# A change to a kernel

A Trainium2 kernel in raw Bass. Each change is traced through the code before it is run; then its result is given, and at the end why.

## The inputs

From the reference program:

~~~python
D_MODEL = 1024
BATCH = 1
SEQ = 512
DEPTH = 1
DEC_BATCH = 1
DEC_SEQ = 32
PAST_LEN = 256
CHUNK = 64
POOL_WIDTH = 512
POOL_GROUPS = 4
POOL_GROUP_DIM = POOL_WIDTH // POOL_GROUPS
POOL_WINDOWS = (2, 4, 8, 16)
POOL_STATE = max(POOL_WINDOWS) - 1
SB_HEADS = 8
SB_HEAD_DIM = 64
SB_WIDTH = SB_HEADS * SB_HEAD_DIM
Q_BLOCK = 128
D_FF = 4 * D_MODEL
PLE_DIM = 256
IN_WIDTH = POOL_WIDTH + 3 * SB_WIDTH + 2 * D_MODEL
EPS = 1e-6
kernel_name = "stickbreak_pool_hybrid_step"
_drawn_inputs = setup_inputs
def setup_inputs(seed: int = 0) -> dict:
    key = jax.random.key(seed)
    ks = jax.random.split(key, 24)
    f32 = jnp.float32
    def nrm(k, shape, scale):
        return jax.random.normal(k, shape, f32) * scale
    return {
        "x_prompt": nrm(ks[0], (BATCH, SEQ, D_MODEL), 1.0),
        "x_sample": nrm(ks[1], (DEC_BATCH, DEC_SEQ, D_MODEL), 1.0),
        "cache_k": nrm(ks[2], (DEPTH, DEC_BATCH, PAST_LEN, SB_HEADS, SB_HEAD_DIM), 1.0),
        "cache_v": nrm(ks[3], (DEPTH, DEC_BATCH, PAST_LEN, SB_HEADS, SB_HEAD_DIM), 1.0),
        "state_pool": nrm(ks[4], (DEPTH, DEC_BATCH, POOL_STATE, POOL_WIDTH), 1.0),
        "p_prompt": nrm(ks[5], (DEPTH, BATCH, SEQ, PLE_DIM), 1.0),
        "p_sample": nrm(ks[6], (DEPTH, DEC_BATCH, DEC_SEQ, PLE_DIM), 1.0),
        "g_mix": 1.0 + nrm(ks[7], (DEPTH, D_MODEL), 0.05),
        "w_in": nrm(ks[8], (DEPTH, D_MODEL, IN_WIDTH), D_MODEL ** -0.5),
        "b_gate": nrm(ks[9], (DEPTH, 2 * D_MODEL), 0.1),
        "w_pool_grp": nrm(ks[10], (DEPTH, POOL_GROUPS, POOL_GROUP_DIM, POOL_GROUP_DIM), POOL_GROUP_DIM ** -0.5),
        "pool_scale": 1.0 + nrm(ks[11], (DEPTH, POOL_WIDTH), 0.1),
        "w_pool_up": nrm(ks[12], (DEPTH, POOL_WIDTH, D_MODEL), POOL_WIDTH ** -0.5),
        "w_sb_up": nrm(ks[13], (DEPTH, SB_WIDTH, D_MODEL), SB_WIDTH ** -0.5),
        "w_out": nrm(ks[14], (DEPTH, D_MODEL, D_MODEL), D_MODEL ** -0.5),
        "g_mlp": 1.0 + nrm(ks[15], (DEPTH, D_MODEL), 0.05),
        "w_up": nrm(ks[16], (DEPTH, D_MODEL, D_FF), D_MODEL ** -0.5),
        "w_down": nrm(ks[17], (DEPTH, D_FF, D_MODEL), D_FF ** -0.5),
        "g_ple": 1.0 + nrm(ks[18], (DEPTH, D_MODEL), 0.05),
        "w_ple_gate": nrm(ks[19], (DEPTH, D_MODEL, D_MODEL), D_MODEL ** -0.5),
        "w_ple_proj": nrm(ks[20], (DEPTH, PLE_DIM, D_MODEL), PLE_DIM ** -0.5),
        "g_final": 1.0 + nrm(ks[21], (D_MODEL,), 0.05),
    }
def setup_inputs(seed=0):
    import zlib
    import numpy as np
    out = dict(_drawn_inputs(seed))
    spreads = {}
    factors = {'b_gate': 2.691, 'g_ple': 23.213}
    for name, (base, spread) in spreads.items():
        noise = np.random.default_rng([zlib.crc32(name.encode()), seed]).standard_normal(out[name].shape)
        drawn = base * np.exp(spread * noise) if base else spread * noise
        out[name] = __import__('jax').numpy.asarray(drawn.astype(out[name].dtype))
    for name, factor in factors.items():
        out[name] = (out[name] * factor).astype(out[name].dtype)
    return out
~~~

## The kernel

This version passes the check below. Parts that the changes do not touch are left out, as marked.

~~~python
from contextlib import ExitStack
import numpy as np
import concourse.bass as bass
from concourse import mybir
ALU = mybir.AluOpType
ACT = mybir.ActivationFunctionType
F32 = mybir.dt.float32
F32R = mybir.dt.float32r
P = 128
D_MODEL = 1024
SEQ = 512
DEC = 32
PAST = 256
TOK = SEQ + DEC
HALF = TOK // 2
HEADS = 8
DH = 64
PAIRS = HEADS * DH // P
GROUPS = 4
WINDOWS = (2, 4, 8, 16)
STATE = max(WINDOWS) - 1
D_FF = 4 * D_MODEL
PLE = 256
EPS = 1e-6
# ... lines 25 to 30 stand in the diff
CHUNKS = D_FF // D_MODEL
MLP_PER = 2 * KT
T_PLE = T_MLP + CHUNKS * MLP_PER
N_TILES = T_PLE + KT
W_RING = 4
# ... lines 36 to 44 stand in the diff
N_STAT2 = N_MLP + CHUNKS * MLP_PER + 1
N_PLE = N_STAT2
# ... lines 47 to 55 left out
PADW = STATE + SEQ + STATE + DEC
U_PROMPT = STATE
U_STATE = STATE + SEQ
U_SAMPLE = U_STATE + STATE
LOG_EXP = "natural_log_exp_and_others"
SIGMOID = "sigmoid_and_others"
# ... lines 62 to 84 left out
def hybrid_step_kernel(nc, w_tiles, x_t, p_t, ck_t, cv, state_t, w_grp, w_ple, vecs,
                       y_t, k_t, v_t, pool_t):
    ctx = ExitStack()
    with ctx:
        def sb(name, shape, dt=F32):
            return ctx.enter_context(nc.sbuf_tensor(name, shape, dt))
        def sem(name):
            return ctx.enter_context(nc.semaphore(name))
        raw = sb("raw", [P, RAW_RING, D_MODEL])
        w_hi = sb("w_hi", [P, W_RING, KT, P], F32R)
        w_lo = sb("w_lo", [P, W_RING, KT, P], F32R)
        a_hi = sb("a_hi", [P, KT * TOK], F32R)
        a_lo = sb("a_lo", [P, KT * TOK], F32R)
        b_hi = sb("b_hi", [P, KT * TOK], F32R)
        b_lo = sb("b_lo", [P, KT * TOK], F32R)
        xt = sb("xt", [P, KT, TOK])
        gates = sb("gates", [P, 2 * KT, TOK])
        rn = sb("rn", [P, TOK])
        ev = sb("ev", [P, 3, 576])
        upad = sb("upad", [P, GROUPS, PADW])
        ysb = sb("ysb", [P, PAIRS, TOK])
        work = sb("work", [P, Z_COLS])
        ckt = sb("ckt", [P, PAIRS, PAST])
        cvn = sb("cvn", [P, PAST // P, HEADS * DH])
        qbd = sb("qbd", [P, PAIRS, 2 * DEC])
        kst = sb("kst", [P, PAIRS, DEC])
        vst = sb("vst", [P, PAIRS, DEC])
        ident = sb("ident", [P, P])
        negtri = sb("negtri", [P, P], F32R)
# ... lines 114 to 120 stand in the diff
            vec[:, 4 * KT:6 * KT], vec[:, 6 * KT:6 * KT + GROUPS])
        def halves(ap):
            return ap.rearrange("p (a c) -> p a c", a=2)
        def cols(buf, k, lo=0, hi=TOK):
            return buf[:, k * TOK + lo:k * TOK + hi]
        def result(n):
            s = result_slot(n)
            return psum[:, 2 * s:2 * s + 2, 0:HALF]
        def pair_result(j, i):
            return result(j if isinstance(i, int) and i == 0 else S1_PER + j)
# ... lines 131 to 134 left out
        zs2_ps = psum[0:DEC, 5, 0:ZS]
        os_ps = psum[:, 6, 0:ZS]
# ... lines 137 to 144 stand in the diff
        acc = work[:, 0:TOK]
        var = work[:, TOK:2 * TOK]
        p_raw = gates[:, 0:2, :]
        wp_raw = gates[:, 2:6, 0:SEQ]
        pr_of, wp_of = 0, 2 * TOK
        taken = sem("taken")
        x_in = [sem(f"x_in{k}") for k in range(KT)]
        vec_in = sem("vec_in")
        grp_in = sem("grp_in")
# ... lines 154 to 159 stand in the diff
        full = sem("full")
        const_made = sem("const_made")
# ... lines 162 to 167 stand in the diff
        var_done = sem("var_done")
        log_done = sem("log_done")
# ... lines 170 to 191 left out
        mean_done = sem("mean_done")
        mhi_done = sem("mhi_done")
        mlo_done = sem("mlo_done")
# ... lines 195 to 198 left out
        sig_done = sem("sig_done")
# ... lines 200 to 208 left out
        psig_done = sem("psig_done")
        fin_done = sem("fin_done")
# ... lines 211 to 222 stand in the diff
                    sp.dma_start(raw[:, s, :], w_tiles[r * RAW_RING + s, :, :]).then_inc(raw_in[s], 16)
            for k in range(KT):
                sp.wait_ge(fin_done, k + 1)
                sp.dma_start(y_t[k, :, :], xt[:, k, :]).then_inc(out_done, 16)
            sp.wait_ge(out_done, 16 * KT)
        @block.gpsimd
        def _(pool):
# ... lines 230 to 232 left out
            for n in range(STATE + 1):
                pool.memset(invc[:, n:n + 1], 1.0 / (n + 1)).then_inc(const_made, 1)
            pool.memset(qbd[:, :, :], 0.0).then_inc(const_made, 1)
            pool.memset(upad[:, :, 0:STATE], 0.0).then_inc(const_made, 1)
            pool.wait_ge(base_made, 3)
            pool.affine_select(out=ident[:, :], in_=ident[:, :], compare_op=ALU.not_equal, fill=1.0,
                               base=0, pattern=[[-1, P]], channel_multiplier=1).then_inc(const_made, 1)
# ... lines 240 to 245 stand in the diff
                    pool.affine_select(out=d, in_=d, compare_op=ALU.is_gt, fill=0.0,
                                       base=0, pattern=[[1, P]], channel_multiplier=-1).then_inc(done, 1)
# ... lines 248 to 273 stand in the diff
                               ACT.Copy).then_inc(whi_done, 1)
            def input_hi(k, g):
                act.activation(cols(a_hi, k), xt[:, k, :], ACT.Copy, scale=g[:, k:k + 1]).then_inc(xhi_done, 1)
            def square(k, n0):
                if k >= 2:
                    act.wait_ge(sq_added, n0 + k - 1)
                act.activation(ev[:, 1 + k % 2, 0:TOK], xt[:, k, :], ACT.Square).then_inc(sq_done, 1)
            def root(nth):
                act.activation(ev[:, 1, 0:TOK], var, ACT.Ln).then_inc(log_done, 1)
                act.wait_ge(log_done, nth)
# ... lines 284 to 299 stand in the diff
            act.wait_ge(var_done, 1)
            root(1)
# ... lines 302 to 309 left out
            def stick_hi(hh, i):
                g = 2 * i + hh
                act.wait_ge(spm_done, g * QB + QB)
                act.activation(b_hi[:, SOF:SOF + Z_COLS], work[:, :], ACT.Copy).then_inc(shi_done, 1)
            def prob(hh, i):
                g = 2 * i + hh
                act.wait_ge(c_done, g + 1)
                act.activation(work[:, :], z_ps, ACT.Exp).then_inc(prob_done, 1)
            def prob_hi(hh, i):
                g = 2 * i + hh
                act.wait_ge(pm_done, g * QB + QB)
# ... lines 321 to 341 stand in the diff
                act.wait_ge(taken, 3 + i * S1_PER)
                act.dma_start(v_t[i, :, :], ev[:, 2, 0:TOK]).then_inc(kv_out[1], 16)
# ... lines 344 to 390 stand in the diff
            act.activation(work_s2, zs2_ps, ACT.Abs).then_inc(act_own, 1)
            act.wait_ge(act_own, 2 * HEADS + 2)
            act.activation(work_s, work_s, ACT.Exp, scale=-1.0).then_inc(act_own, 1)
            act.activation(work_s2, work_s2, ACT.Exp, scale=-1.0).then_inc(act_own, 1)
# ... lines 395 to 413 stand in the diff
                act.wait_ge(mix_done, m + 1)
                act.activation(cols(b_hi, m), gates[:, m, :], ACT.Copy).then_inc(bhi_done, 1)
            tables(LOG_EXP)
# ... lines 417 to 419 left out
            for m in range(KT):
                split(T_OUT + m + AHEAD)
                act.wait_ge(taken, N_OUT + m + 1)
# ... lines 423 to 465 left out
            for s in kv_out:
                act.wait_ge(s, 16 * PAIRS)
        @block.tensor
        def _(pe):
            def product(out, hi, lo, rhi, rlo, first, last, check=True):
                pe.matmul(out, hi, rhi, start=first, stop=False, skip_group_check=True)
                pe.matmul(out, hi, rlo, start=False, stop=False, skip_group_check=True)
                return pe.matmul(out, lo, rhi, start=False, stop=last, skip_group_check=True)
            def take(n, i=0, per=0):
# ... lines 475 to 484 stand in the diff
                                  start=(q == 0), stop=False, skip_group_check=True)
                    for h in range(2):
                        pe.matmul(base[:, h, :], w_hi[:, s, wk, :], cols(lo, k, h * HALF, (h + 1) * HALF),
                                  start=False, stop=False, skip_group_check=True)
                    for h in range(2):
                        mm = pe.matmul(base[:, h, :], w_lo[:, s, wk, :],
                                       cols(hi, k, h * HALF, (h + 1) * HALF),
                                       start=False, stop=(q == len(ks) - 1), skip_group_check=True)
                return mm
            def weights(t, i=0, per=0):
                pe.wait_ge(wlo_done, t + 1 + i * per)
# ... lines 496 to 505 stand in the diff
                    mm = pe.matmul(out[:, h, :], negone[:, :].bitcast(F32), acc[:, h * HALF:(h + 1) * HALF],
# ... lines 507 to 518 left out
            def sums(hh, i):
                g = 2 * i + hh
                pe.wait_ge(slo_done, g + 1)
                for b in range(QB):
                    for c in range(b, QB):
                        lhs = negtri if c == b else negone
                        z = z_ps[:, Z_OFF[b] + P * (c - b):Z_OFF[b] + Z_LEN[b]]
                        for part in (b_hi, b_lo):
                            mm = pe.matmul(z, lhs[:, :], part[:, SOF + Z_OFF[c]:SOF + Z_OFF[c] + Z_LEN[c]],
                                           start=False, stop=(c == QB - 1), skip_group_check=True)
                mm.then_inc(c_done, 1)
            def outputs(hh, i):
                g = 2 * i + hh
                pe.wait_ge(plo_done, g + 1)
                if hh == 0:
                    pe.wait_ge(vlo_done, i + 1)
                else:
                    pe.wait_ge(y_done, g)
                for b in range(QB):
                    vs = slice(VOF + P * b, VOF + P * (b + 1))
                    ps = slice(SOF + Z_OFF[b], SOF + Z_OFF[b] + Z_LEN[b])
                    mm = product(o_ps[:, P * b:SEQ], b_hi[:, vs], b_lo[:, vs], b_hi[:, ps], b_lo[:, ps],
                                 b == 0, b == QB - 1)
                mm.then_inc(o_done, 1)
# ... lines 543 to 549 left out
            def group(g):
# ... lines 551 to 554 left out
                pe.wait_ge(mlo_done, g + 1)
                wg = slice(GOF + g * P, GOF + (g + 1) * P)
                hi, lo = mean_part(0, g), mean_part(1, g)
# ... lines 558 to 560 left out
                mm.then_inc(full, 1)
            def pool_part(m):
# ... lines 563 to 601 stand in the diff
            pair(PAIRS - 1)
            for g in range(GROUPS):
# ... lines 604 to 609 stand in the diff
                for p in range(PAIRS):
                    pe.matmul(zs_ps[:, b * ZS + p * 2 * DEC:b * ZS + (p + 1) * 2 * DEC],
# ... lines 612 to 617 left out
            take(N_VS)
# ... lines 619 to 626 stand in the diff
                z = zs_ps[:, b * ZS:(b + 1) * ZS]
                pe.matmul(z, tri, work[:, b * ZS:(b + 1) * ZS], start=False, stop=False, skip_group_check=True)
                if b == 0:
                    pe.matmul(z, one, work[:, ZS:2 * ZS], start=False, stop=False, skip_group_check=True)
# ... lines 631 to 638 stand in the diff
                o = os_ps[:, p * 2 * DEC:(p + 1) * 2 * DEC]
                q = slice(p * 2 * DEC, (p + 1) * 2 * DEC)
                for b in range(2):
                    pe.matmul(o, cvn[:, b, P * p:P * (p + 1)], work[:, b * ZS:(b + 1) * ZS][:, q],
                              start=(b == 0), stop=False, skip_group_check=True)
# ... lines 644 to 650 stand in the diff
                weights(t)
# ... lines 652 to 654 left out
                dense(result(n), t % W_RING, [(k, m % 2 * 4 + k) for k in range(4)], A).then_inc(full, 1)
# ... lines 656 to 661 left out
            def mlp(c, j):
# ... lines 663 to 668 left out
                ready = None
                if isinstance(c, int) and c == 0 and j == 0:
                    ready = lambda k: (xlo_done, KT + k + 1)
                if j == KT:
                    ready = lambda k: (hlo_done, c * KT + (k + 1))
# ... lines 674 to 707 left out
        def _(dve):
            own = [0]
            def link(ins):
                own[0] += 1
                ins.then_inc(dve_own, 1)
                dve.wait_ge(dve_own, own[0])
            def split(t, i=0, per=0):
                s = t % W_RING
                dve.wait_ge(whi_done, t + 1 + i * per)
                dve.tensor_tensor(w_lo[:, s, :, :].rearrange("p k c -> p (k c)"), raw[:, t % RAW_RING, :],
                                  w_hi[:, s, :, :].rearrange("p k c -> p (k c)"), ALU.subtract).then_inc(wlo_done, 1)
            def input_lo(k, g, n0):
                dve.wait_ge(xhi_done, n0 + k + 1)
# ... lines 721 to 727 stand in the diff
                else:
                    dve.wait_ge(sq_added, n0 + k)
                    dve.tensor_tensor(acc, acc, e, ALU.add).then_inc(sq_added, 1)
            def embeddings_lo():
                dve.wait_ge(pt_done, 2)
                dve.tensor_tensor(b_lo[:, pr_of:pr_of + 2 * TOK].rearrange("p (k t) -> p k t", k=2), p_raw,
                                  b_hi[:, pr_of:pr_of + 2 * TOK].rearrange("p (k t) -> p k t", k=2),
                                  ALU.subtract).then_inc(ptlo_done, 1)
                dve.tensor_tensor(b_lo[:, wp_of:wp_of + 4 * SEQ].rearrange("p (k t) -> p k t", k=4), wp_raw,
                                  b_hi[:, wp_of:wp_of + 4 * SEQ].rearrange("p (k t) -> p k t", k=4),
                                  ALU.subtract).then_inc(ptlo_done, 1)
            def inverse_rms(sums, nth, signal):
                dve.tensor_scalar(halves(var), sums, -1.0 / D_MODEL, EPS, ALU.mult, ALU.add).then_inc(signal, 1)
# ... lines 741 to 743 left out
                link(dve.tensor_tensor(t, t, var, ALU.mult))
                link(dve.scalar_tensor_tensor(out=rn[:, :], in0=t, scalar=1.5, in1=r, op0=ALU.add, op1=ALU.mult))
# ... lines 746 to 760 stand in the diff
            split(3)
            dve.wait_ge(stat0, 1)
            inverse_rms(psum[:, 6:8, 0:HALF], 1, var_done)
            def stick(hh, i):
                g = 2 * i + hh
                dve.wait_ge(ln_done, g + 1)
                dve.scalar_tensor_tensor(out=work[:, :], in0=z_ps, scalar=0.0, in1=work[:, :],
                                         op0=ALU.max, op1=ALU.add).then_inc(sp_done, 1)
            def stick_lo(hh, i):
                dve.wait_ge(shi_done, 2 * i + hh + 1)
                dve.tensor_tensor(b_lo[:, SOF:SOF + Z_COLS], work[:, :], b_hi[:, SOF:SOF + Z_COLS],
                                  ALU.subtract).then_inc(slo_done, 1)
            def prob_lo(hh, i):
                dve.wait_ge(phi_done, 2 * i + hh + 1)
                dve.tensor_tensor(b_lo[:, SOF:SOF + Z_COLS], work[:, :], b_hi[:, SOF:SOF + Z_COLS],
                                  ALU.subtract).then_inc(plo_done, 1)
            def head_out(hh, i):
                r = slice(DH * hh, DH * hh + DH)
                dve.wait_ge(o_done, 2 * i + hh + 1)
                dve.tensor_copy(ysb[r, i, 0:SEQ], o_ps[r, :]).then_inc(y_done, 1)
            def gate(jj, i):
                j = 4 + jj
# ... lines 783 to 808 stand in the diff
                dve.scalar_tensor_tensor(out=halves(cols(a_lo, PAIRS + g)), in0=result(N_GRP + g),
                                         scalar=pscale[:, g:g + 1], in1=halves(cols(a_hi, PAIRS + g)),
                                         op0=ALU.mult, op1=ALU.subtract).then_inc(taken, 1)
            def pair(i):
                first = isinstance(i, int) and i == 0
                last = isinstance(i, int) and i == PAIRS - 1
# ... lines 815 to 821 stand in the diff
                dve.wait_ge(taken, 1 + i * S1_PER)
                for h in range(2):
                    r = slice(DH * h, DH * (h + 1))
                    dve.tensor_copy(qbd[r, i, DEC * h:DEC * (h + 1)], q[r, SEQ:TOK])
# ... lines 826 to 833 stand in the diff
                normed(1, k, i, S1_PER, pair_result(1, i)).then_inc(taken, 1)
                dve.wait_ge(taken, 2 + i * S1_PER)
                dve.tensor_copy(kst[:, i, :], k[:, SEQ:TOK])
                dve.wait_ge(qkhi_done, 2 * i + 2)
                dve.tensor_tensor(b_lo[:, KOF:KOF + TOK], k, b_hi[:, KOF:KOF + TOK], ALU.subtract)\
# ... lines 839 to 849 stand in the diff
                u = upad[:, i, :]
                dve.tensor_tensor(u[:, U_PROMPT:U_PROMPT + HALF], pair_result(3, i)[:, 0, :], rn[:, 0:HALF], ALU.mult)
                dve.tensor_tensor(u[:, U_PROMPT + HALF:U_STATE], pair_result(3, i)[:, 1, 0:SEQ - HALF],
                                  rn[:, HALF:SEQ], ALU.mult)
                dve.tensor_tensor(u[:, U_SAMPLE:PADW], pair_result(3, i)[:, 1, SEQ - HALF:HALF],
                                  rn[:, SEQ:TOK], ALU.mult).then_inc(taken, 1)
# ... lines 856 to 862 left out
                split(AHEAD + 4, i, S1_PER)
# ... lines 864 to 894 stand in the diff
            pair(PAIRS - 1)
            ah = a_hi[:, 0:PAIRS * TOK].rearrange("p (k t) -> p k t", k=PAIRS)
            al = a_lo[:, 0:PAIRS * TOK].rearrange("p (k t) -> p k t", k=PAIRS)
            def heads_lo(nth, c):
                dve.wait_ge(ybhi_done, nth)
                dve.tensor_tensor(al[:, :, c], ysb[:, :, c], ah[:, :, c], ALU.subtract).then_inc(yblo_done, 1)
            def gated(n, g, nth):
                dve.wait_ge(sig_done, nth)
                dve.wait_ge(full, n + 1)
                dve.tensor_tensor(halves(gates[:, g, :]), result(n), halves(gates[:, g, :]), ALU.mult)\
# ... lines 905 to 928 stand in the diff
                o = os_ps.rearrange("p (k q) -> p k q", k=PAIRS)
                dve.tensor_copy(ysb[r, :, SEQ:TOK], o[r, :, DEC * h:DEC * (h + 1)]).then_inc(y_done, 1)
# ... lines 931 to 937 stand in the diff
                gated(N_ATT + m, KT + m, KT + m + 1)
                dve.wait_ge(taken, N_ATT + m + 1)
# ... lines 940 to 944 left out
            def add_residual(n, m, i=0, per=0):
                dve.wait_ge(full, n + 1 + i * per)
# ... lines 947 to 1003 left out
def kernel(x_prompt, x_sample, cache_k, cache_v, state_pool, p_prompt, p_sample,
# ... lines 1005 to 1036 left out
        "w_tiles": np.stack(tiles),
# ... lines 1038 to 1048 left out
    ins = [nc.dram_tensor(n, a.shape, F32, kind="ExternalInput").ap() for n, a in arrays.items()]
# ... lines 1050 to 1059 left out
~~~

## The check

Each version is built for the chip and then run in the instruction-level simulator with its race detector on. The run must end, and the outputs must be finite and agree with the reference within bounds. A version can fail by a data race, a semaphore race, a deadlock, NaN or inf, wrong values, a read of memory that it has not written, or a refusal by the build. The simulator fills memory that was never written with NaN and refuses most reads of bytes that still belong to an earlier tile.

## Change 1, to the kernel above

~~~diff
--- before.py
+++ after.py
@@ -25,6 +25,7 @@
 KT = D_MODEL // P
 QB = SEQ // P
 S1_PER = 8
+POOL_SQUARES = KT // 2
 T_MIX = PAIRS * S1_PER
 T_OUT = T_MIX + KT
 T_MLP = T_OUT + KT
@@ -36,9 +37,9 @@
 RAW_RING = 2
 AHEAD = W_RING - 1
 N_GRP = T_MIX
-N_VS = N_GRP + GROUPS + 2
-N_POOL = [N_GRP + GROUPS + m + (m >= 2) for m in range(KT)]
-N_ATT = N_VS + KT - 1
+N_VS = N_GRP + GROUPS + KT // 2
+N_POOL = [N_GRP + GROUPS + m + (m >= KT // 2) for m in range(KT)]
+N_ATT = N_GRP + GROUPS + KT + 1
 N_OUT = N_ATT + KT
 N_STAT1 = N_OUT + KT + 1
 N_MLP = N_STAT1
@@ -114,7 +115,7 @@
         negone = sb("negone", [P, P], F32R)
         vec = sb("vec", [P, 4 * KT + 2 * KT + GROUPS])
         invc = sb("invc", [P, STATE + 1])
-        mean3 = [sb("mean3_hi", [P, TOK], F32R), sb("mean3_lo", [P, TOK], F32R)]
+        mean0 = [sb("mean0_hi", [P, TOK], F32R), sb("mean0_lo", [P, TOK], F32R)]
         psum = ctx.enter_context(nc.psum_tensor("psum", [P, 8, 512], F32))
         g_mix, g_mlp, g_ple, g_fin, bgate, pscale = (
             vec[:, 0:KT], vec[:, KT:2 * KT], vec[:, 2 * KT:3 * KT], vec[:, 3 * KT:4 * KT],
@@ -137,8 +138,10 @@
         QOF, KOF, VOF, SOF, GOF = 0, TOK, 2 * TOK, 2 * TOK + SEQ, KT * TOK - GROUPS * P
         MOF = SOF + Z_COLS
         assert MOF + TOK <= GOF
+        gates_flat = gates[:, :, :].rearrange("p k t -> p (k t)")
+        window = [gates_flat[:, 2 * KT * TOK - n * PADW:][:, 0:PADW] for n in (1, 2)]
         def mean_part(part, g):
-            return mean3[part][:, :] if g == 3 else (b_hi, b_lo)[part][:, (MOF, QOF, KOF)[g]:][:, 0:TOK]
+            return mean0[part][:, :] if g == 0 else (b_hi, b_lo)[part][:, (QOF, KOF, MOF)[g - 1]:][:, 0:TOK]
         work_s = work[:, 0:2 * ZS]
         work_s2 = work[0:DEC, 2 * ZS:3 * ZS]
         vsn = work[0:DEC, 3 * ZS:3 * ZS + HEADS * DH]
@@ -154,6 +157,9 @@
         past_in = sem("past_in")
         state_in = sem("state_in")
         ple_in = sem("ple_in")
+        half_in = sem("half_in")
+        half_hi_done = sem("half_hi_done")
+        half_lo_done = sem("half_lo_done")
         raw_in = [sem(f"raw_in{s}") for s in range(RAW_RING)]
         whi_done = sem("whi_done")
         wlo_done = sem("wlo_done")
@@ -162,6 +168,7 @@
         base_made = sem("base_made")
         xhi_done = sem("xhi_done")
         xlo_done = sem("xlo_done")
+        pool_own = sem("pool_own")
         sq_done = sem("sq_done")
         sq_added = sem("sq_added")
         stat0 = sem("stat0")
@@ -211,12 +218,19 @@
         out_done = sem("out_done")
         pool_out = sem("pool_out")
         block = ctx.enter_context(nc.Block())
+        N_CONST = STATE + 1 + 5
         @block.sync
         def _(sp):
-            for k in range(KT):
-                sp.dma_start(xt[:, k, :], x_t[k, :, :]).then_inc(x_in[k], 16)
-                if k < RAW_RING:
-                    sp.dma_start(raw[:, k, :], w_tiles[k, :, :]).then_inc(raw_in[k], 16)
+            first = (("w", 0), ("x", 0), ("x", 1), ("w", 1), ("x", 2), ("x", 3), ("x", 4), ("w", 2), ("x", 5),
+                     ("x", 6), ("x", 7))
+            for what, n in first:
+                if what == "x":
+                    sp.dma_start(xt[:, n, :], x_t[n, :, :]).then_inc(x_in[n], 16)
+                elif n < 2:
+                    part = slice(n * D_MODEL // 2, (n + 1) * D_MODEL // 2)
+                    sp.dma_start(raw[:, 0, part], w_tiles[0, :, part]).then_inc(half_in, 16)
+                else:
+                    sp.dma_start(raw[:, 1, :], w_tiles[1, :, :]).then_inc(raw_in[1], 16)
             with sp.Fori(1, N_TILES // RAW_RING) as r:
                 for s in range(RAW_RING):
                     sp.wait_ge(wlo_done, r * RAW_RING + (s - RAW_RING + 1))
@@ -240,6 +254,44 @@
             pool.affine_select(out=negtri[:, :], in_=work[:, 0:P], compare_op=ALU.is_ge, fill=0.0,
                                base=0, pattern=[[-1, P]], channel_multiplier=1).then_inc(const_made, 1)
             pool.tensor_copy(negone[:, :], work[:, P:2 * P]).then_inc(const_made, 1)
+            pool_own_count = [0]
+            def link(ins):
+                pool_own_count[0] += 1
+                ins.then_inc(pool_own, 1)
+                pool.wait_ge(pool_own, pool_own_count[0])
+            pool.wait_ge(const_made, N_CONST)
+            for k in range(POOL_SQUARES):
+                x, e = xt[:, k, :], ev[:, 1 + k % 2, 0:TOK]
+                pool.wait_ge(x_in[k], 16)
+                if k == 0:
+                    pool.tensor_tensor(acc, x, x, ALU.mult).then_inc(sq_added, 1)
+                else:
+                    link(pool.tensor_tensor(e, x, x, ALU.mult))
+                    pool.wait_ge(sq_added, k)
+                    pool.tensor_tensor(acc, acc, e, ALU.add).then_inc(sq_added, 1)
+            def window_sums(g):
+                pool.wait_ge(taken, 4 + g * S1_PER)
+                if g == 0:
+                    pool.wait_ge(state_in, 16)
+                u = upad[:, g, :]
+                pool.dma_start(pool_t[0, :, g, :], u[:, U_STATE - STATE:U_STATE]).then_inc(pool_out, 16)
+                pool.dma_start(pool_t[1, :, g, :], u[:, PADW - STATE:PADW]).then_inc(pool_out, 16)
+                src, lo, reach = u, 0, 1
+                for level in range(WINDOWS[g].bit_length() - 1):
+                    dst = window[level % 2]
+                    link(pool.tensor_tensor(dst[:, lo + reach:PADW], src[:, lo + reach:PADW],
+                                            src[:, lo:PADW - reach], ALU.add))
+                    src, lo, reach = dst, lo + reach, 2 * reach
+                return src
+            def window_mean(g, src):
+                w, u = WINDOWS[g], upad[:, g, :]
+                early = src[:, U_PROMPT:U_PROMPT + w]
+                full_sum, mean = src[:, U_PROMPT + w:PADW], src[:, U_PROMPT:PADW]
+                pool.tensor_scalar(full_sum, full_sum, 1.0 / w, None, ALU.mult)
+                link(pool.tensor_tensor(early, early, invc[:, 0:w], ALU.mult))
+                pool.wait_ge(pool_out, 32 * (g + 1))
+                pool.tensor_tensor(u[:, U_PROMPT:PADW], mean, u[:, U_PROMPT:PADW], ALU.subtract)\
+                    .then_inc(mean_done, 1)
             def mask_diagonals(done):
                 for b in range(QB):
                     d = work[:, Z_OFF[b]:Z_OFF[b] + P]
@@ -248,26 +300,27 @@
             for g in range(HEADS):
                 pool.wait_ge(sp_done, g + 1)
                 mask_diagonals(spm_done)
+                if g % 2 == 0:
+                    sums = window_sums(g // 2)
+                if g == HEADS - 2:
+                    window_mean(g // 2, sums)
                 pool.wait_ge(prob_done, g + 1)
                 mask_diagonals(pm_done)
+                if g % 2 == 0 and g != HEADS - 2:
+                    window_mean(g // 2, sums)
             new = work_s2.rearrange("p (h q) -> p h q", h=HEADS)
             for ready, done in ((sp_done, spm_done), (prob_done, pm_done)):
                 pool.wait_ge(ready, HEADS + 1)
                 pool.affine_select(out=new, in_=new, compare_op=ALU.is_gt, fill=0.0,
                                    base=0, pattern=[[0, HEADS], [1, DEC]], channel_multiplier=-1).then_inc(done, 1)
-        N_CONST = STATE + 1 + 5
         @block.scalar
         def _(act):
             act.dma_start(vec[:, :], vecs).then_inc(vec_in, 16)
-            act.dma_start(ev[:, 0, 0:GROUPS * P], w_grp).then_inc(grp_in, 16)
-            act.dma_start(ckt[:, :, :], ck_t).then_inc(past_in, 16)
-            act.dma_start(cvn[:, :, :], cv).then_inc(past_in, 16)
-            act.dma_start(upad[:, :, U_STATE:U_SAMPLE], state_t).then_inc(state_in, 16)
             def split(t, i=0, per=0, left=None):
                 if left is None:
                     left = results_by(t - W_RING)
                 s = t % W_RING
-                act.wait_ge(raw_in[t % RAW_RING], 16 * (t // RAW_RING + 1) + i * (16 * per // RAW_RING))
+                act.wait_ge(raw_in[t % RAW_RING], 16 * (t // RAW_RING + t % RAW_RING) + i * (16 * per // RAW_RING))
                 if left:
                     act.wait_ge(full, left + i * per)
                 act.activation(w_hi[:, s, :, :].rearrange("p k c -> p (k c)"), raw[:, t % RAW_RING, :],
@@ -284,16 +337,27 @@
                 act.activation(ev[:, 1, 0:TOK], ev[:, 1, 0:TOK], ACT.Exp, scale=-0.5).then_inc(root_done, 1)
             def tables(name):
                 act.preload_act_table_set(name)
+            def half(n, done):
+                part = slice(n * D_MODEL // 2, (n + 1) * D_MODEL // 2)
+                act.wait_ge(half_in, 16 * (n + 1))
+                act.activation(w_hi[:, 0, :, :].rearrange("p k c -> p (k c)")[:, part], raw[:, 0, part],
+                               ACT.Copy).then_inc(done, 1)
             tables(LOG_EXP)
-            split(0)
+            half(0, half_hi_done)
             act.wait_ge(vec_in, 16)
             for k in range(KT):
                 act.wait_ge(x_in[k], 16)
                 input_hi(k, g_mix)
-                if k in (3, 7):
-                    split(1 if k == 3 else 2)
-            for k in range(KT):
+                if k == 1:
+                    half(1, whi_done)
+                if k == 4:
+                    split(1)
+            act.dma_start(ev[:, 0, 0:GROUPS * P], w_grp).then_inc(grp_in, 16)
+            act.dma_start(upad[:, :, U_STATE:U_SAMPLE], state_t).then_inc(state_in, 16)
+            for k in range(POOL_SQUARES, KT):
                 square(k, 0)
+                if k == POOL_SQUARES + 1:
+                    split(2)
             act.wait_ge(grp_in, 16)
             act.activation(b_hi[:, GOF:GOF + GROUPS * P], ev[:, 0, 0:GROUPS * P], ACT.Copy).then_inc(ghi_done, 1)
             split(3)
@@ -321,21 +385,28 @@
                 act.activation(b_hi[:, SOF:SOF + Z_COLS], work[:, :], ACT.Copy).then_inc(phi_done, 1)
             def mean_hi(g):
                 act.wait_ge(mean_done, g + 1)
-                act.activation(mean_part(0, g), ev[:, 2, 0:TOK], ACT.Copy).then_inc(mhi_done, 1)
+                out = mean_part(0, g)
+                act.activation(out[:, 0:SEQ], upad[:, g, U_PROMPT:U_STATE], ACT.Copy)
+                act.activation(out[:, SEQ:TOK], upad[:, g, U_SAMPLE:PADW], ACT.Copy).then_inc(mhi_done, 1)
+            def sigmoid(m):
+                act.activation(gates[:, m, :], gates[:, m, :], ACT.Sigmoid,
+                               bias=bgate[:, m:m + 1]).then_inc(sig_done, 1)
             def pair(i):
                 first = isinstance(i, int) and i == 0
                 last = isinstance(i, int) and i == PAIRS - 1
                 if not first:
-                    prob(1, i - 1)
                     split(AHEAD + 0, i, S1_PER, 0)
-                    prob_hi(1, i - 1)
                 act.wait_ge(taken, 1 + i * S1_PER)
                 act.activation(b_hi[:, QOF:QOF + TOK], ev[:, 0, 0:TOK], ACT.Copy).then_inc(qkhi_done, 1)
                 split(AHEAD + 1, i, S1_PER, 1)
                 act.wait_ge(taken, 2 + i * S1_PER)
                 act.activation(b_hi[:, KOF:KOF + TOK], ev[:, 1, 0:TOK], ACT.Copy).then_inc(qkhi_done, 1)
                 act.dma_start(k_t[i, :, :], ev[:, 1, 0:TOK]).then_inc(kv_out[0], 16)
+                if not first:
+                    prob(1, i - 1)
                 split(AHEAD + 2, i, S1_PER, 2)
+                if not first:
+                    prob_hi(1, i - 1)
                 chain(0, i)
                 split(AHEAD + 3, i, S1_PER, 3)
                 stick_hi(0, i)
@@ -344,47 +415,44 @@
                 act.wait_ge(vt_done, i + 1)
                 act.activation(b_hi[:, VOF:VOF + SEQ], o_ps, ACT.Copy).then_inc(vhi_done, 1)
                 split(AHEAD + 4, i, S1_PER, 4)
+                if last:
+                    tables(SIGMOID)
+                    for m in range(KT):
+                        sigmoid(m)
+                    tables(LOG_EXP)
+                    mean_hi(0)
+                split(AHEAD + 5, i, S1_PER, 5)
                 prob(0, i)
-                split(AHEAD + 5, i, S1_PER, 5)
+                split(AHEAD + 6, i, S1_PER, 6)
                 prob_hi(0, i)
-                if last:
-                    mean_hi(0)
                 chain(1, i)
-                split(AHEAD + 6, i, S1_PER, 6)
+                split(AHEAD + 7, i, S1_PER, 7)
                 if last:
                     mean_hi(1)
                 stick_hi(1, i)
                 if last:
                     mean_hi(2)
-                split(AHEAD + 7, i, S1_PER, 7)
-                if last:
                     mean_hi(3)
             pair(0)
+            act.dma_start(ckt[:, :, :], ck_t).then_inc(past_in, 16)
+            act.dma_start(cvn[:, :, :], cv).then_inc(past_in, 16)
             with act.Fori(1, PAIRS - 1) as i:
                 pair(i)
             pair(PAIRS - 1)
-            act.dma_start(pool_t[0, :, :, :], upad[:, :, U_STATE - STATE:U_STATE]).then_inc(pool_out, 16)
-            act.dma_start(pool_t[1, :, :, :], upad[:, :, PADW - STATE:PADW]).then_inc(pool_out, 16)
             def group_hi(g):
                 act.wait_ge(full, N_GRP + g + 1)
                 act.activation(halves(cols(a_hi, PAIRS + g)), result(N_GRP + g), ACT.Copy,
                                scale=pscale[:, g:g + 1]).then_inc(ghi_done, 1)
-            def sigmoid(m):
-                act.activation(gates[:, m, :], gates[:, m, :], ACT.Sigmoid,
-                               bias=bgate[:, m:m + 1]).then_inc(sig_done, 1)
-            prob(1, PAIRS - 1)
             for g in range(GROUPS):
                 group_hi(g)
+            split(T_MIX + AHEAD)
+            split(T_MIX + 1 + AHEAD)
+            prob(1, PAIRS - 1)
             prob_hi(1, PAIRS - 1)
-            split(T_MIX + AHEAD)
-            tables(SIGMOID)
-            act.wait_ge(taken, T_MIX)
-            for m in range(4):
-                sigmoid(m)
+            split(T_MIX + 2 + AHEAD)
             act.wait_ge(y_done, HEADS)
             av = a_hi[:, 0:PAIRS * TOK].rearrange("p (k t) -> p k t", k=PAIRS)
             act.activation(av[:, :, 0:SEQ], ysb[:, :, 0:SEQ], ACT.Copy).then_inc(ybhi_done, 1)
-            tables(LOG_EXP)
             act.wait_ge(z_done, HEADS + 1)
             act.wait_ge(plo_done, HEADS)
             act.activation(work_s, zs_ps, ACT.Abs).then_inc(act_own, 1)
@@ -395,19 +463,16 @@
             act.wait_ge(act_own, 2 * HEADS + 4)
             act.activation(work_s, work_s, ACT.Ln, bias=1.0).then_inc(act_own, 1)
             act.activation(work_s2, work_s2, ACT.Ln, bias=1.0).then_inc(ln_done, 1)
-            split(T_MIX + 1 + AHEAD)
+            split(T_MIX + 3 + AHEAD)
             act.wait_ge(c_done, HEADS + 1)
             act.activation(work_s, zs_ps, ACT.Exp).then_inc(act_own, 1)
             act.activation(work_s2, zs2_ps, ACT.Exp).then_inc(prob_done, 1)
             tables(SIGMOID)
-            for m in range(4, KT + 2):
-                sigmoid(m)
-            split(T_MIX + 2 + AHEAD)
             act.wait_ge(y_done, HEADS + 2)
             act.activation(av[:, :, SEQ:TOK], ysb[:, :, SEQ:TOK], ACT.Copy).then_inc(ybhi_done, 1)
-            for m in range(2, KT):
+            act.wait_ge(taken, T_MIX)
+            for m in range(KT):
                 sigmoid(KT + m)
-            split(T_MIX + 3 + AHEAD)
             for m in range(KT):
                 if m % 2 == 0:
                     split(T_MIX + KT // 2 + m // 2 + AHEAD)
@@ -475,10 +540,12 @@
                 before = result_before(n) if isinstance(i, int) and i == 0 else n - 2
                 if before is not None:
                     pe.wait_ge(taken, taken_by(before) + i * per)
-            def dense(base, s, ks, acts, ready=None):
+            def dense(base, s, ks, acts, ready=None, weights_ready=None):
                 for q, (k, wk) in enumerate(ks):
                     if ready is not None:
                         pe.wait_ge(*ready(k))
+                    if weights_ready is not None and k % (KT // 2) == 0:
+                        pe.wait_ge(*weights_ready(k))
                     hi, lo = acts
                     for h in range(2):
                         pe.matmul(base[:, h, :], w_hi[:, s, wk, :], cols(hi, k, h * HALF, (h + 1) * HALF),
@@ -496,10 +563,10 @@
             ALL = [(k, k) for k in range(KT)]
             A = (a_hi, a_lo)
             B = (b_hi, b_lo)
-            def tile(j, i, ready=None):
+            def tile(j, i):
                 weights(j, i, S1_PER)
                 take(j, i, S1_PER)
-                dense(pair_result(j, i), j % W_RING, ALL, A, ready).then_inc(full, 1)
+                dense(pair_result(j, i), j % W_RING, ALL, A).then_inc(full, 1)
             def stats(n):
                 out = psum[:, 6:8, 0:HALF] if n is None else result(n)
                 for h in range(2):
@@ -563,39 +630,40 @@
                 t, n = T_MIX + m // 2, N_POOL[m]
                 weights(t)
                 take(n)
-                if m == 0:
-                    pe.wait_ge(taken, N_GRP + GROUPS)
-                dense(result(n), t % W_RING, [(PAIRS + k, m % 2 * 4 + k) for k in range(4)], A).then_inc(full, 1)
+                dense(result(n), t % W_RING, [(PAIRS + k, m % 2 * 4 + k) for k in range(4)], A,
+                      (lambda k: (taken, N_GRP + 1 + k - PAIRS)) if m == 0 else None).then_inc(full, 1)
             def pair(i):
                 first = isinstance(i, int) and i == 0
-                tile(0, i, (lambda k: (xlo_done, k + 1)) if first else None)
-                if not first:
-                    outputs(1, i - 1)
+                if first:
+                    dense(result(0), 0, ALL, A, lambda k: (xlo_done, k + 1),
+                          lambda k: (half_lo_done, 1) if k < KT // 2 else (wlo_done, 1)).then_inc(full, 1)
+                else:
+                    tile(0, i)
                 tile(1, i)
                 if first:
                     pe.wait_ge(const_made, N_CONST)
                     pe.wait_ge(sq_added, KT)
                     stats(None).then_inc(stat0, 1)
+                else:
+                    sums(1, i - 1)
                 tile(2, i)
                 if first:
                     pe.wait_ge(var_done, 1)
                     tile(3, i)
                     pe.wait_ge(taken, 4)
+                else:
+                    outputs(1, i - 1)
                 scores(0, i)
                 if not first:
                     tile(3, i)
                 v_rows(i)
                 tile(4, i)
-                if first:
-                    tile(5, i)
+                tile(5, i)
                 sums(0, i)
-                tile(6 if first else 5, i)
+                tile(6, i)
                 outputs(0, i)
                 scores(1, i)
-                if not first:
-                    tile(6, i)
                 tile(7, i)
-                sums(1, i)
             pair(0)
             with pe.Fori(1, PAIRS - 1) as i:
                 pair(i)
@@ -604,6 +672,9 @@
                 group(g)
             pool_part(0)
             pool_part(1)
+            sums(1, PAIRS - 1)
+            pool_part(2)
+            pool_part(3)
             outputs(1, PAIRS - 1)
             pe.wait_ge(past_in, 32)
             for b in range(2):
@@ -619,8 +690,8 @@
             for p in range(PAIRS):
                 mm = pe.transpose(psum[0:DEC, 2 * result_slot(N_VS), P * p:P * (p + 1)], vst[:, p, :], ident[:, :])
             mm.then_inc(full, 1)
-            pool_part(2)
-            pool_part(3)
+            pool_part(4)
+            pool_part(5)
             pe.wait_ge(spm_done, HEADS * QB + 1)
             tri, one = negtri[:, :].bitcast(F32), negone[:, :].bitcast(F32)
             for b in range(2):
@@ -631,8 +702,7 @@
                 pe.matmul(z, one[0:DEC, :], work_s2, start=False, stop=True, skip_group_check=True)
             pe.matmul(zs2_ps, tri[0:DEC, 0:DEC], work_s2, start=False, stop=True,
                       skip_group_check=True).then_inc(c_done, 1)
-            pool_part(4)
-            pool_part(5)
+            pool_part(6)
             pe.wait_ge(pm_done, HEADS * QB + 1)
             pe.wait_ge(taken, N_VS + 1)
             for p in range(PAIRS):
@@ -644,7 +714,6 @@
                 mm = pe.matmul(o, vsn[:, P * p:P * (p + 1)], work_s2[:, q], start=False, stop=True,
                                skip_group_check=True)
             mm.then_inc(o_done, 1)
-            pool_part(6)
             pool_part(7)
             for m in range(KT):
                 t, n = T_MIX + KT // 2 + m // 2, N_ATT + m
@@ -721,7 +790,7 @@
                 dve.scalar_tensor_tensor(out=cols(a_lo, k), in0=xt[:, k, :], scalar=g[:, k:k + 1],
                                          in1=cols(a_hi, k), op0=ALU.mult, op1=ALU.subtract).then_inc(xlo_done, 1)
             def add_square(k, n0):
-                dve.wait_ge(sq_done, n0 + k + 1)
+                dve.wait_ge(sq_done, n0 - POOL_SQUARES + k + 1)
                 e = ev[:, 1 + k % 2, 0:TOK]
                 if k == 0:
                     dve.tensor_copy(acc, e).then_inc(sq_added, 1)
@@ -746,15 +815,24 @@
             def normed(n, out, i=0, per=0, banks=None):
                 dve.wait_ge(full, n + 1 + i * per)
                 return dve.tensor_tensor(halves(out), result(n) if banks is None else banks, halves(rn[:, :]), ALU.mult)
-            split(0)
+            def half(n, hi_done, done):
+                part = slice(n * D_MODEL // 2, (n + 1) * D_MODEL // 2)
+                dve.wait_ge(hi_done, 1)
+                dve.tensor_tensor(w_lo[:, 0, :, :].rearrange("p k c -> p (k c)")[:, part], raw[:, 0, part],
+                                  w_hi[:, 0, :, :].rearrange("p k c -> p (k c)")[:, part],
+                                  ALU.subtract).then_inc(done, 1)
+            half(0, half_hi_done, half_lo_done)
             dve.wait_ge(vec_in, 16)
             for k in range(KT):
                 input_lo(k, g_mix, 0)
-                if k in (3, 7):
-                    split(1 if k == 3 else 2)
-            dve.wait_ge(const_made, N_CONST)
-            for k in range(KT):
+                if k == 1:
+                    half(1, whi_done, wlo_done)
+                if k == 4:
+                    split(1)
+            for k in range(POOL_SQUARES, KT):
                 add_square(k, 0)
+                if k == POOL_SQUARES + 1:
+                    split(2)
             dve.wait_ge(ghi_done, 1)
             dve.tensor_tensor(b_lo[:, GOF:GOF + GROUPS * P], ev[:, 0, 0:GROUPS * P],
                               b_hi[:, GOF:GOF + GROUPS * P], ALU.subtract).then_inc(glo_done, 1)
@@ -783,26 +861,11 @@
                 dve.wait_ge(full, j + 1 + i * S1_PER)
                 dve.tensor_tensor(halves(gates[:, 4 * i + jj, :]), pair_result(j, i), halves(rn[:, :]), ALU.mult)\
                    .then_inc(taken, 1)
-            def window_mean(g):
-                w, u = WINDOWS[g], upad[:, g, :]
-                src, lo, reach = u, 0, 1
-                for level in range(w.bit_length() - 1):
-                    dst = ev[:, level % 2, :]
-                    link(dve.tensor_tensor(dst[:, lo + reach:PADW], src[:, lo + reach:PADW],
-                                           src[:, lo:PADW - reach], ALU.add))
-                    src, lo, reach = dst, lo + reach, 2 * reach
-                early = src[:, U_PROMPT:U_PROMPT + w]
-                link(dve.scalar_tensor_tensor(out=early, in0=early, scalar=float(w), in1=invc[:, 0:w],
-                                              op0=ALU.mult, op1=ALU.mult))
-                if g > 0:
-                    dve.wait_ge(mlo_done, g)
-                for a, n, d in ((U_PROMPT, SEQ, 0), (U_SAMPLE, DEC, SEQ)):
-                    ins = dve.scalar_tensor_tensor(out=ev[:, 2, d:d + n], in0=src[:, a:a + n], scalar=1.0 / w,
-                                                   in1=u[:, a:a + n], op0=ALU.mult, op1=ALU.subtract)
-                ins.then_inc(mean_done, 1)
             def mean_lo(g):
                 dve.wait_ge(mhi_done, g + 1)
-                dve.tensor_tensor(mean_part(1, g), ev[:, 2, 0:TOK], mean_part(0, g), ALU.subtract)\
+                hi, lo = mean_part(0, g), mean_part(1, g)
+                dve.tensor_tensor(lo[:, 0:SEQ], upad[:, g, U_PROMPT:U_STATE], hi[:, 0:SEQ], ALU.subtract)
+                dve.tensor_tensor(lo[:, SEQ:TOK], upad[:, g, U_SAMPLE:PADW], hi[:, SEQ:TOK], ALU.subtract)\
                    .then_inc(mlo_done, 1)
             def group_lo(g):
                 dve.wait_ge(ghi_done, g + 2)
@@ -815,7 +878,6 @@
                 q, k, v = (ev[:, n, 0:TOK] for n in range(3))
                 if not first:
                     split(AHEAD + 0, i, S1_PER)
-                    prob_lo(1, i - 1)
                 dve.wait_ge(full, 1 + i * S1_PER)
                 dve.scalar_tensor_tensor(out=halves(q), in0=pair_result(0, i), scalar=DH ** -0.5, in1=halves(rn[:, :]),
                                          op0=ALU.mult, op1=ALU.mult).then_inc(taken, 1)
@@ -826,8 +888,6 @@
                 dve.wait_ge(qkhi_done, 2 * i + 1)
                 dve.tensor_tensor(b_lo[:, QOF:QOF + TOK], q, b_hi[:, QOF:QOF + TOK], ALU.subtract)\
                    .then_inc(qklo_done, 1)
-                if not first:
-                    head_out(1, i - 1)
                 split(AHEAD + 1, i, S1_PER)
                 if not first:
                     dve.wait_ge(kv_out[0], 16 * i)
@@ -839,11 +899,14 @@
                    .then_inc(qklo_done, 1)
                 split(AHEAD + 2, i, S1_PER)
                 if not first:
+                    prob_lo(1, i - 1)
+                if not first:
                     dve.wait_ge(kv_out[1], 16 * i)
                 normed(2, v, i, S1_PER, pair_result(2, i)).then_inc(taken, 1)
                 dve.wait_ge(taken, 3 + i * S1_PER)
                 dve.tensor_copy(vst[:, i, :], v[:, SEQ:TOK])
                 if not first:
+                    head_out(1, i - 1)
                     stick(0, i)
                     split(AHEAD + 3, i, S1_PER)
                 dve.wait_ge(full, 4 + i * S1_PER)
@@ -864,31 +927,25 @@
                 gate(0, i)
                 split(AHEAD + 5, i, S1_PER)
                 if last:
+                    dve.wait_ge(mean_done, GROUPS)
+                gate(1, i)
+                split(AHEAD + 6, i, S1_PER)
+                if last:
+                    mean_lo(0)
+                prob_lo(0, i)
+                gate(2, i)
+                head_out(0, i)
+                split(AHEAD + 7, i, S1_PER)
+                stick(1, i)
+                if last:
+                    mean_lo(1)
+                stick_lo(1, i)
+                gate(3, i)
+                if last:
+                    mean_lo(2)
+                    mean_lo(3)
                     for s in kv_out:
                         dve.wait_ge(s, 16 * PAIRS)
-                    dve.wait_ge(state_in, 16)
-                    window_mean(0)
-                prob_lo(0, i)
-                if last:
-                    mean_lo(0)
-                gate(1, i)
-                head_out(0, i)
-                split(AHEAD + 6, i, S1_PER)
-                stick(1, i)
-                if last:
-                    window_mean(1)
-                    mean_lo(1)
-                gate(2, i)
-                if last:
-                    window_mean(2)
-                stick_lo(1, i)
-                if last:
-                    mean_lo(2)
-                split(AHEAD + 7, i, S1_PER)
-                if last:
-                    window_mean(3)
-                    mean_lo(3)
-                gate(3, i)
             pair(0)
             with dve.Fori(1, PAIRS - 1) as i:
                 pair(i)
@@ -905,24 +962,25 @@
                    .then_inc(taken, 1)
             for g in range(GROUPS):
                 group_lo(g)
-            prob_lo(1, PAIRS - 1)
             split(T_MIX + AHEAD)
             gated(N_POOL[0], 0, 1)
             gated(N_POOL[1], 1, 2)
+            split(T_MIX + 1 + AHEAD)
+            prob_lo(1, PAIRS - 1)
+            gated(N_POOL[2], 2, 3)
+            gated(N_POOL[3], 3, 4)
+            split(T_MIX + 2 + AHEAD)
             head_out(1, PAIRS - 1)
+            heads_lo(1, slice(0, SEQ))
             dve.wait_ge(full, N_VS + 1)
             dve.tensor_copy(vsn, psum[0:DEC, 2 * result_slot(N_VS), :]).then_inc(taken, 1)
-            heads_lo(1, slice(0, SEQ))
             dve.wait_ge(ln_done, HEADS + 1)
             dve.scalar_tensor_tensor(out=work_s, in0=zs_ps, scalar=0.0, in1=work_s, op0=ALU.max, op1=ALU.add)
             dve.scalar_tensor_tensor(out=work_s2, in0=zs2_ps, scalar=0.0, in1=work_s2,
                                      op0=ALU.max, op1=ALU.add).then_inc(sp_done, 1)
-            gated(N_POOL[2], 2, 3)
-            gated(N_POOL[3], 3, 4)
-            split(T_MIX + 1 + AHEAD)
             gated(N_POOL[4], 4, 5)
             gated(N_POOL[5], 5, 6)
-            split(T_MIX + 2 + AHEAD)
+            split(T_MIX + 3 + AHEAD)
             dve.wait_ge(o_done, HEADS + 1)
             for h in range(2):
                 r = slice(DH * h, DH * (h + 1))
@@ -931,7 +989,6 @@
             heads_lo(2, slice(SEQ, TOK))
             gated(N_POOL[6], 6, 7)
             gated(N_POOL[7], 7, 8)
-            split(T_MIX + 3 + AHEAD)
             for m in range(KT):
                 if m % 2 == 0:
                     split(T_MIX + KT // 2 + m // 2 + AHEAD)
~~~

### Trace

1. The hunks in order.
- Constants: `POOL_SQUARES = 4`; N_VS and N_POOL renumbered, N_ATT rewritten.
- `mean3` becomes `mean0`; `window` aliases the tail of `gates`; `mean_part` is remapped.
- New semaphores `half_in`, `half_hi_done`, `half_lo_done`, `pool_own`.
- SP: tile 0 of the weights arrives in two half DMAs between the x DMAs, both on `half_in`.
- GpSimd: squares 0..3, window sums and means, and the two pool state stores.
- ACT: the `raw_in` formula, `half`, moved DMAs, moved `prob`, `sigmoid` and `mean_hi`.
- PE: `weights_ready`, reordered pair, reordered tail.
- DVE: `half`, fewer squares, window code removed, reordered pair and tail.

2. Numbering. N_GRP = 32, so N_VS = 40, N_POOL = 36..39 then 41..44, and N_ATT = 45. PE issues pool parts 0..3, the VS transposes, then 4..7. DVE takes 36..39, copies `vsn`, then takes 41..44. `full` and `taken` therefore follow the same order, and the numbering agrees.

3. `raw_in` formula, `16 * (t // RAW_RING + t % RAW_RING)`. Tile 1 gives 16, the start-up load. Tile 2 gives 16, the first loop load into slot 0, because slot 0's start-up load no longer uses `raw_in[0]`. Tile 3 gives 32. Per pair 64 is added, four loads per slot. SP at r=1, s=0 waits `wlo_done` 1, which `half(1, whi_done, wlo_done)` supplies after both halves on the in-order DVE. This closes.

4. Half weights at PE. For k=0 it waits `half_lo_done` 1 and for k=4 `wlo_done` 1. A half is 512 columns, four blocks of 128, so k 0..3 lie in half 0. DVE waited on each hi half first. The consumers are ordered.

5. `half_in` itself. SP issues `raw[:, 0, 0:512]` with `.then_inc(half_in, 16)`, then x0 and x1, then `raw[:, 0, 512:1024]` with `.then_inc(half_in, 16)`. No wait stands between these four `dma_start` calls, so both halves can be in flight together. ACT's `half(0)` waits `half_in >= 16`, and `half(1)` waits 32. Can the value 16 come from anything but the first DMA? The Trainium skill on DMA says a completion is up to 16 separate +1 writes, that completion is not FIFO per issuing engine, and that two DMAs in flight sharing one semaphore let an earlier threshold pass before the earlier DMA has landed. Some of the 16 can belong to the second half, or all of them. No line orders the second DMA after the wait for 16. The wait for 32 is sound because it counts everything; the wait for 16 is open.

6. Comparison with the other DMA counters. `x_in` has one semaphore per k. `raw_in[s]` refills a slot only after `wlo_done`, which lies behind ACT's wait on the former load. `past_in` is waited only at 32. `kv_out[0]` is waited at 16·i by DVE before the k write that leads to the next store. `pool_out`: `window_mean(g)` waits 32·(g+1) before `window_sums(g+1)` issues two more, so the total is whole at each wait. Only `half_in` has a partial threshold with two unordered increments.

7. Squares. Constants count 16 + 1 + 1 + 1 + 1 + 1 = 21 = N_CONST, and GpSimd waits for that before writing `acc` over the staging in `work`. It raises `sq_added` 1..4. ACT's square 4 waits for 3, which is after square 2 was read from `ev` row 1; square 5 waits for 4, after square 3. DVE's add 4 waits `sq_done` 1 and `sq_added` 4. Each increment above 4 follows a wait on 4, so the two engines' increments do not mix.

8. Windows in `gates`. PADW = 574; the total is 8704 columns, so the windows are 8130..8703 and 7556..8129, touching gate tiles 13 to 15. Does a gate write meet them? Pair 3 writes tile 12 by `gate(0)`, ending at column 7071; `gate(1)` follows `dve.wait_ge(mean_done, GROUPS)`. GpSimd reaches `window_mean(3)` at g=6 from `sp_done` 7 and `taken` 28, both earlier on DVE, without `prob_done` 7. No collision and no cycle.

9. `upad`. The sums wait for `taken` 4+8g and, at first, `state_in`. The stores finish before the in-place mean, by the `pool_out` wait. ACT reads after `mean_done`, DVE after `mhi_done`. Level to level, `link` waits for GpSimd's own completion. The `mean_hi(1)` write to the Q region follows `chain(1, 3)`, behind the second scores, whose body is among the lines left out.

10. Reordered pair, i=1. PE runs tile 0, tile 1, sums(1,0), tile 2, outputs(1,0), scores(0,1). ACT's `prob(1,0)` precedes split 2, whose weights tile 5 uses, and `c_done` comes before tile 2, whose weights are already made. DVE's `prob_lo(1,0)` waits `phi_done`, after ACT's split needing `full` 10, already given by tile 1. The `v` result needs tile 2, issued before outputs. `head_out` then frees `o_ps`. The last pair adds sigmoids of tiles 0..7, written in pairs 0 and 1. No cycle appears.

11. Tail. Split T_MIX+4 needs pool parts 0 and 1, issued before `sums(1, 3)`; DVE takes both before `prob_lo(1, 3)`. `sigmoid(KT + m)` follows `taken` T_MIX. This closes as far as the printed lines go.

12. Weighing. The one open place is the first half's wait: threshold 16 on `half_in`, two unordered DMAs that each add 16. It occurs at the very start, and the fault is structural even where the simulated timing happens to deliver the halves in order. The forecast is a semaphore race. The doubt left is whether the detector regards two transfers of one queue as ordered.

Verdict before the run: it fails with a semaphore race (chance of passing: 27 in 100).

### Result

The version failed with a semaphore race.

~~~text
SemaphoreRace: Activation (I-294) waits for semaphore $114 half_in >= 16, which can be met by SP (I-52) (incremented it to 16) and also by SP (I-55) (incremented it to 32): on hardware the wait may pass after either.
~~~

## Trying a fix

Step 5 found it: `half(0, half_hi_done)` is Activation I-294 waiting for `half_in >= 16`, and SP I-52 and I-55 are the two unordered half loads raising it to 16 and 32. Each half needs its own semaphore. Other printed partial DMA waits have separate semaphores or ordered issues.

~~~diff
--- before.py
+++ after.py
@@ -158,5 +158,5 @@
         state_in = sem("state_in")
         ple_in = sem("ple_in")
-        half_in = sem("half_in")
+        half_in = [sem(f"half_in{n}") for n in range(2)]
         half_hi_done = sem("half_hi_done")
         half_lo_done = sem("half_lo_done")
@@ -229,5 +229,5 @@
                 elif n < 2:
                     part = slice(n * D_MODEL // 2, (n + 1) * D_MODEL // 2)
-                    sp.dma_start(raw[:, 0, part], w_tiles[0, :, part]).then_inc(half_in, 16)
+                    sp.dma_start(raw[:, 0, part], w_tiles[0, :, part]).then_inc(half_in[n], 16)
                 else:
                     sp.dma_start(raw[:, 1, :], w_tiles[1, :, :]).then_inc(raw_in[1], 16)
@@ -340,5 +340,5 @@
             def half(n, done):
                 part = slice(n * D_MODEL // 2, (n + 1) * D_MODEL // 2)
-                act.wait_ge(half_in, 16 * (n + 1))
+                act.wait_ge(half_in[n], 16)
                 act.activation(w_hi[:, 0, :, :].rearrange("p k c -> p (k c)")[:, part], raw[:, 0, part],
                                ACT.Copy).then_inc(done, 1)
~~~

Each half semaphore now receives one DMA's 16, so a wait for 16 names exactly that half. Both loads can still be in flight together, and `raw_in` counts are untouched. The cost is one more semaphore. The first error may have hidden a later fault in the reordered pair or tail, where some bodies are left out; the printed waits show neither a cycle nor another partial DMA threshold, so a pass is likely. Chance of passing: 80 in 100.

The patched version failed with a data race.

~~~text
RaceCondition: Single-core race (core 0)
WRITE(w_hi) without proper synchronization with prior op READ(w_hi) which is PE instruction #402, but this WRITE is only synchronized with PE instructions through #398.
Prior Instruction I-1479 :  PE Matmult out=[dt.float32@psum_set+1536:[[4096, 128], [1, 272]]] in=[dt.float32r@a_lo_set+272:[[4352, 128], [1, 272]], dt.float32r@w_hi_set+3072:[[4096, 128], [1, 128]]] start_tensor_calc=False stop_tensor_calc=False tile_size=(128, 128) tile_position=(0, 0) 
Current Instruction I-398 : ACT Activation wait:S[raw_in1]>=R[Activation_tmp_395] out=[dt.float32r@w_hi_set+3072:[[4096, 128], [1, 1024]]] in=[dt.float32@raw_set+1024:[[2048, 128], [1, 1024]], 0, 1, 0] func=ActivationFunctionType.Copy  update:S[whi_done]++1
~~~

### A second try, on top of the first

The first try closed `half_in`; an ordering fault behind it now shows. In `w_hi`, offset 3072 is slot 3, and raw offset 1024 is an odd tile. ACT's I-398 fits `split(AHEAD + 0, i, S1_PER, 0)`: tile 11 at i=1 replaces tile 7. PE #402, I-1479, fits tile 7's fourth matmul, with `a_lo` column 272. Since `left` is 0, `if left:` skips the `full` wait. Formerly `prob(1, i - 1)` waited on `sums` after tile 7; moving it removed that order. The split needs `full` at 8·i; a wait there keeps the new order. DVE's `head_out(1, i - 1)` likewise moved behind the increment to `taken` 3+8·i. `v_rows` is left out but likely overwrites `o_ps`, so PE should wait for `y_done` 2·i.

~~~diff
--- before.py
+++ after.py
@@ -396,4 +396,5 @@
                 last = isinstance(i, int) and i == PAIRS - 1
                 if not first:
+                    act.wait_ge(full, i * S1_PER)
                     split(AHEAD + 0, i, S1_PER, 0)
                 act.wait_ge(taken, 1 + i * S1_PER)
@@ -657,4 +658,5 @@
                 if not first:
                     tile(3, i)
+                    pe.wait_ge(y_done, 2 * i)
                 v_rows(i)
                 tile(4, i)
~~~

At i=1 `full` 8 is tile 7's own increment, so slot 3 is free before the split; DVE follows `whi_done`. Tile 7's weights and result slot are released earlier, so no cycle arises. `y_done` 2·i needs tile 2 and `outputs(1, i - 1)`, both already issued. Both counters rise on one engine in order. The remaining risk is another lost order in left-out bodies or the tail, which leaves a pass more likely than not. Chance of passing: 74 in 100.

The patched version passed the check.

The pass shows that neither race is reported any more. It does not test the two hunks of the second try apart, and the patched version was not run on a chip. The waits on `half_in[n]` and on `full` cure the two reported faults. The `y_done` wait guesses at the left-out body of `v_rows`. No message asked for it. ACT's printed copy of `o_ps` after its wait on `vt_done` indicates that `v_rows` writes where `head_out(1, i - 1)` reads, so that order is needed; whether a left-out line gave it already cannot be told from the printed code.

## Why change 1 failed

The Trainium skill's DMA page gives the first rule: each DMA posts up to 16 separate +1 writes, and two DMAs in flight on one semaphore can fill an earlier threshold before the earlier DMA has landed. Before the change tile 0 came as one load on `raw_in[0]`, and the next load on that semaphore was issued only behind `wlo_done`, so after ACT's wait for the first.

The second rule: a ring slot that one engine reads and another rewrites may be rewritten only after a wait that follows its last reader, and moving the work that carried such a wait removes the order unless another wait gives it.

A chip could be harmed: the DMA page records stale reads on trn2 from the shared count, so ACT could convert columns of half 0 that have not landed. This kernel itself was not run there.

The trace in hindsight. Step 5 decided the first fault, and step 6 correctly singled out `half_in` as the only partial threshold with unordered increments.

One clause of step 5 is false: "or all of them". Both halves span 128 partitions, so by the DMA page each uses the same 16 engines, and an engine's strongly ordered +1 lands after its earlier writes. The second transfer can then have posted no more than the first, so at most 8 of the first 16. The first message's "either" is looser than that page here; both leave the wait unsafe.

The first result settles step 12's doubt for this wait: the detector does not take the increments of these two transfers of one queue on `half_in` as ordered. Steps 9 and 11 rested partly on left-out lines.

Step 12's "The one open place" is false. Step 10 followed the moved `prob` for deadlock but did not ask which overwrite its wait had protected, and so missed the race on `w_hi` that the second run showed. The patched version restores that order with a wait for `full` at 8·i.

To carry over. When one load is split into several DMAs, check that any wait for less than the total count has its own semaphore, or that the later DMA is issued only after that wait is met or after the DMAs that it counts have completed. When a wait is moved, check every overwrite that used to stand behind it.
